# A change to a kernel

A Trainium2 kernel in raw Bass. Each change is traced through the code before it is run; then its result is given, and at the end why.

## The inputs

From the reference program:

~~~python
D_MODEL = 1024
BATCH = 1
SEQ = 1024
DEPTH = 2
DEC_BATCH = 1
DEC_SEQ = 32
PAST_LEN = 128
CHUNK = 64
N_EVEN = (DEPTH + 1) // 2
N_ODD = DEPTH // 2
PLE_DIM = 256
NORM_EPS = 1e-6
NEG_INF = -1e30
CONV_W = 4
A_WIDTH = D_MODEL // 2
A_BLOCKS = 8
A_BLK = A_WIDTH // A_BLOCKS
RG_C = 8.0
B_HEADS = 8
B_KV_HEADS = 2
B_HEAD_DIM = 64
B_GROUPS = B_HEADS // B_KV_HEADS
B_Q = B_HEADS * B_HEAD_DIM
B_KV = B_KV_HEADS * B_HEAD_DIM
WINDOW = 128
WIN_CHUNKS = WINDOW // CHUNK
L0_IN = 2 * A_WIDTH + B_Q + 2 * B_KV
L0_MIX = A_WIDTH + B_Q
C_WIDTH = D_MODEL
C_HEADS = 4
C_HEAD_DIM = C_WIDTH // C_HEADS
C_QK_BLK = 4
L1_IN = 3 * C_WIDTH + 2 * C_HEADS
D_FF = ((8 * D_MODEL + 3 * 256 - 1) // (3 * 256)) * 256
kernel_name = 'hybrid_streaming_rglru_swa_mlstm_step'
~~~

The reference program's inputs, by name, type and shape:

~~~text
x_prompt: float32 [1, 1024, 1024]
x_sample: float32 [1, 32, 1024]
cache_a_conv: float32 [1, 1, 3, 512]
state_a_h: float32 [1, 1, 512]
cache_b_k: float32 [1, 1, 128, 2, 64]
cache_b_v: float32 [1, 1, 128, 2, 64]
cache_c_conv: float32 [1, 1, 3, 1024]
state_c_C: float32 [1, 1, 4, 256, 256]
state_c_n: float32 [1, 1, 4, 256]
state_c_m: float32 [1, 1, 4]
p_prompt: float32 [2, 1, 1024, 256]
p_sample: float32 [2, 1, 32, 256]
norm_mix_g: float32 [2, 1024]
norm_ffn_g: float32 [2, 1024]
final_g: float32 [1024]
ab_w_in: float32 [1, 1024, 1792]
ab_conv_w: float32 [1, 4, 512]
ab_conv_b: float32 [1, 512]
ab_w_r: float32 [1, 8, 64, 64]
ab_b_r: float32 [1, 512]
ab_w_i: float32 [1, 8, 64, 64]
ab_b_i: float32 [1, 512]
ab_lambda: float32 [1, 512]
ab_sinks: float32 [1, 8]
ab_w_out: float32 [1, 1024, 1024]
c_w_in: float32 [1, 1024, 3080]
c_b_gate: float32 [1, 8]
c_conv_w: float32 [1, 4, 1024]
c_conv_b: float32 [1, 1024]
c_w_q: float32 [1, 256, 4, 4]
c_w_k: float32 [1, 256, 4, 4]
c_norm_g: float32 [1, 1024]
c_w_out: float32 [1, 1024, 1024]
ffn_w_in: float32 [2, 1024, 5632]
ffn_w_out: float32 [2, 2816, 1024]
ple_w_proj: float32 [2, 256, 1024]
ple_w_gate: float32 [2, 1024, 1024]
~~~

## The kernel

This version passes the check below. Parts that the changes do not touch are left out, as marked.

~~~python
from contextlib import ExitStack
import numpy as np
import concourse.bass as bass
from concourse import mybir
F32 = mybir.dt.float32
F32R = mybir.dt.float32r
ALU = mybir.AluOpType
ACT = mybir.ActivationFunctionType
AX = mybir.AxisListType
ds = bass.ds
P = 128
D = 1024
KT = D // P
TP, TS = 1024, 32
TOK = TP + TS
NT = 3
TW = TOK // NT
# ... lines 18 to 20 left out
AT = 4
# ... lines 22 to 28 left out
H = 4
# ... lines 30 to 38 left out
B0_FFN = B0_OUT + B_OUT0
B0_PLE = B0_FFN + B_FFN
B1_GATE = B0_PLE + B_PLE
# ... lines 42 to 45 left out
B1_FFN = B1_OUT + 8
B1_PLE = B1_FFN + B_FFN
NBLK = B1_PLE + B_PLE
NW = 4
NRAW = 2
# ... lines 51 to 57 left out
NVEC = (_at + 7) // 8 * 8
# ... lines 59 to 61 left out
        self.eng, self.sem, self.n = eng, sem, 0
# ... lines 63 to 70 left out
def build(nc, I, O):
    with ExitStack() as ctx:
# ... lines 73 to 75 left out
        def sem(name):
            return ctx.enter_context(nc.semaphore(name))
# ... lines 78 to 84 left out
        raw = at("raw", 0, [P, NRAW, KT * P])
        wh = at("wh", o_wh, [P, NW, KT, P], F32R)
# ... lines 87 to 98 left out
        ybuf = at("ybuf", m, [P, KT, TOK])
# ... lines 100 to 111 left out
        seeds = at("seeds", o_vecs + NVEC + 288, [P, 24])
# ... lines 113 to 144 left out
        cols = at("cols", c + 3712, [P, CH, 4, H])
        decay = at("decay", c + 3856, [P, CH, H])
# ... lines 147 to 150 left out
        vb = at("vb", c + 6580, [P, H, HC + 1])
        ob = at("ob", c + 7608, [P, H, HC])
        cs = at("cs", c + 8632, [P, H, 2, HC + 1])
        kw = at("kw", c + 10688, [P, KT, P])
        dw = at("dw", c + 11712, [P, H, P])
        sw = at("sw", c + 12224, [P, H, P])
        hb = at("hb", c + 12736, [P, H, HC])
# ... lines 158 to 160 left out
        iq = at("iq", m + 14784, [P, H, HC + 1])
# ... lines 162 to 167 left out
        vod = nc.dram_tensor("vod", [CH, P, 2 * D], F32, kind="Internal").ap()
        arowd = nc.dram_tensor("arowd", [H, CH * P], F32, kind="Internal").ap()
        raw_landed = [sem(f"raw_landed{i}") for i in range(NRAW)]
# ... lines 171 to 177 stand in the diff
        acc_free = sem("acc_free")
        init_done = sem("init_done")
        vec_in = sem("vec_in")
# ... lines 181 to 189 left out
        lam_exp = sem("lam_exp")
        sp_ready = sem("sp_ready")
# ... lines 192 to 196 left out
        cconv_sent = sem("cconv_sent")
        m_kept = sem("m_kept")
        m_sent = sem("m_sent")
        c_sent = sem("c_sent")
        y_sent = sem("y_sent")
        x_in = sem("x_in")
        xt_in = [sem(f"xt_in{i}") for i in range(NT)]
        sq_ready = sem("sq_ready")
        sq_added = sem("sq_added")
        ss_done = sem("ss_done")
        rt_ready = sem("rt_ready")
        rstd_ready = sem("rstd_ready")
        xt_ready = sem("xt_ready")
# ... lines 210 to 221 left out
        y_ready = sem("y_ready")
# ... lines 223 to 225 left out
        fill_free = sem("fill_free")
# ... lines 227 to 301 left out
        def tail_acc(phase, u):
            return DONE0[phase] + sum(tt < NT - 1 for _, tt in TAIL[phase][SKIP[phase]:u + 1])
        def tail_free(phase, u):
# ... lines 305 to 313 stand in the diff
            return DONE0["in0"] + sum(tt < NT - 1 for _, tt in IN0[:u + 1])
        def in0_read(p):
            return FREE0["in0"] + max(u for u, (q, _) in enumerate(IN0) if q == p) + 1
# ... lines 317 to 320 left out
        def q_filled(n):
            last = (q_cols(n)[0] + q_cols(n)[1] - 1) // TW
            return 4 * last
# ... lines 324 to 343 left out
        def hilo(pe, out, whi, wlo, mhi, mlo, first, last):
            pe.matmul(out, whi, mhi, start=first, stop=False)
            pe.matmul(out, whi, mlo, start=False, stop=False)
            return pe.matmul(out, wlo, mhi, start=False, stop=last)
        @block.sync
        def _(sp):
            for p, b in enumerate((0, 1, 2, 3, 4, 5, 10, 11, 12, 13, 6, 7, 8, 9)):
                sp.wait_ge(raw_free, p + 1)
                sp.dma_start(raw[:, p % NRAW, :], I["wstream"][b]).then_inc(raw_landed[p % NRAW], 16)
                if p == 3:
                    sp.dma_start(ua[:, :, 3 + TP:6 + TP], I["a_conv"]).then_inc(m0_in, 16)
                    sp.dma_start(lbd[:, :, :, :], I["lbd"]).then_inc(m0_in, 16)
                    sp.dma_start(ident[:, :], I["ident"]).then_inc(m0_in, 16)
                    sp.dma_start(kt[:, 9 * P:10 * P], I["kc"]).then_inc(m0_in, 16)
                    sp.dma_start(vtok[:, 9, :], I["vc"]).then_inc(m0_in, 16)
            for i in range(B_IN0 // NRAW, NBLK // NRAW):
# ... lines 360 to 365 stand in the diff
            pool.memset(seeds[:, 1:2], 0.0).then_inc(block_done, NW)
            pool.memset(seeds[:, 2:3], 0.0).then_inc(acc_free, 6)
            pool.memset(seeds[:, 3:4], 0.0).then_inc(down_added, DA)
            pool.memset(seeds[:, 4:5], 0.0).then_inc(silu_done, 2)
            for j, s_ in enumerate((rt_ready, rstd_ready, ss_done, xt_ready, xl_ready, cl_ready, num_read, cup_read,
                                    hb_ready, htr_done, ple_added)):
                pool.memset(seeds[:, 8 + j:9 + j], 0.0).then_inc(s_, 1)
            for j in range(2):
                pool.memset(seeds[:, 20 + j:21 + j], 0.0).then_inc(stage_out[j], 16)
            pool.memset(seeds[:, 6:7], 0.0).then_inc(zero_ready, 1)
            zero = seeds[:, 6:7].to_broadcast([P, KT * P])
            pool.wait_ge(zero_ready, 1)
            later = {B0_FFN + 2: XLN["ffn0"] + KT * NT, B1_FFN + 2: XLN["ffn1"] + KT * NT,
                     B1_GATE + 1: XLN["mix1"] + KT * 2, B1_GATE + 2: XLN["mix1"] + KT * NT}
            for b in range(NBLK):
                j, r = b % NW, b % NRAW
                pool.wait_ge(raw_landed[r], 16 * (b // NRAW + 1))
                pool.wait_ge(block_done, b + 1)
# ... lines 384 to 387 left out
                hi = wh[:, j, :, :].rearrange("p k c -> p (k c)")
                lo = wl[:, j, :, :].rearrange("p k c -> p (k c)")
                if b in ACT_HIGH:
                    pool.wait_ge(high_made, ACT_HIGH.index(b) + 1)
                else:
                    pool.tensor_tensor(hi, raw[:, r, :], zero, ALU.add).then_inc(hi_made, 1)
                    pool.wait_ge(hi_made, b + 1 - sum(a < b for a in ACT_HIGH))
                pool.tensor_tensor(lo, raw[:, r, :], hi.bitcast(F32), ALU.subtract).then_inc(raw_free, 1)
        def split_count(b):
            return b + 1 + NRAW
# ... lines 398 to 400 left out
        def _(pe):
# ... lines 402 to 411 left out
            def tail_phase(phase, b0, ni, xl_at=None, last_chunk=None):
                for u, (j, tt) in enumerate(TAIL[phase]):
# ... lines 414 to 420 left out
                    pe.wait_ge(raw_free, split_count(b0 + j))
                    pe.wait_ge(acc_free, tail_free(phase, u) - 6)
# ... lines 423 to 429 left out
                    mm.then_inc(acc_done if tt < NT - 1 else block_done, 1)
# ... lines 431 to 433 left out
            def dense(slot, b, free, bank0, xl_at=None):
                pe.wait_ge(raw_free, split_count(b))
                for tt in range(NT):
                    pe.wait_ge(acc_free, free + tt + 1)
# ... lines 438 to 443 left out
                    mm.then_inc(acc_done if tt < NT - 1 else block_done, 1)
# ... lines 445 to 558 left out
            def ffn(layer, b0):
                xl_at = XLN[f"ffn{layer}"]
                c0 = FCH * layer
                def up(cx, b, slot0, first=False):
                    for f in range(2):
                        pe.wait_ge(raw_free, split_count(b + 2 * f + 1))
                        for tt in range(NT):
                            pair = 6 * cx + 3 * f + tt
                            if first and f == 0:
                                out = f"out{layer}"
                                last = max(u for u in range(18, 24) if tail_bank(out, u) in (2 * tt, 2 * tt + 1))
# ... lines 570 to 681 left out
            for half in range(2):
                for i in range(0, 2):
                    for pr in range(2):
# ... lines 685 to 688 left out
                        for j in range(CH):
# ... lines 690 to 692 left out
                            pe.wait_ge(acc_free, FREE0["vo1"] - 6 + 9 * pair + j + 1)
# ... lines 694 to 701 left out
                            else:
                                mm.then_inc(block_done, 2)
# ... lines 704 to 730 left out
            def chunk(n, last):
# ... lines 732 to 753 left out
                for h in (2, 3):
                    if n != 1:
                        across(h)
# ... lines 757 to 763 stand in the diff
                        pe.wait_ge(cup_read, 1 + 8 * n + u - 3)
                    pe.matmul(bank((0, 1, 4, 5)[u % 4], HC + 1), kw[:, u, :], vb[:, u // 2, :],
                              start=True, stop=True).then_inc(cup_done, 1)
            pe.wait_ge(acc_free, FREE0["vo1"] + 72)
# ... lines 768 to 779 left out
            ffn(1, B1_FFN)
# ... lines 781 to 783 left out
        def _(dve):
            step = Steps(dve, dve_step)
            def rstd_of(ni, tt):
                g = 3 * ni + tt
                dve.wait_ge(rt_ready, 1 + g + 1)
                dve.reciprocal(rstd[:, tt * TW:(tt + 1) * TW], rt[:, :]).then_inc(rstd_ready, 1)
            def low(ni, tt, k):
                sl = slice(tt * TW, (tt + 1) * TW)
# ... lines 792 to 797 left out
            def add_squares(ni, u):
                sums, sqb = tail_sums(ni)
                tt = TAIL[PHASE[ni]][u][1]
                sl = slice(tt * TW, (tt + 1) * TW)
# ... lines 802 to 804 left out
            def final(tt, k):
                sl = slice(tt * TW, (tt + 1) * TW)
                dve.wait_ge(rstd_ready, 1 + 3 * 4 + tt + 1)
                dve.scalar_tensor_tensor(ybuf[:, k, sl], x[:, k, sl], vec("g_fin", k), rstd[:, sl],
                                         ALU.mult, ALU.mult).then_inc(xt_ready, 1)
            def tail_phase(ni, add):
                skip = SKIP[PHASE[ni]]
# ... lines 812 to 821 stand in the diff
                    if ni < 4 and u >= 17:
                        for k in (0, 1):
# ... lines 824 to 834 stand in the diff
                        low(ni, 1, k)
                    for k in range(KT):
                        low(ni, 2, k)
# ... lines 838 to 844 stand in the diff
                        final(2, k)
            def unit_wait(tt, done, b):
                if tt < NT - 1:
                    dve.wait_ge(acc_done, done)
                else:
                    dve.wait_ge(block_done, done_count(b))
            def tail_unit_wait(phase, b0, u):
# ... lines 852 to 854 left out
                else:
                    dve.wait_ge(block_done, done_count(b0 + j))
            def out_phase(phase, b0, ni, layer):
                def add(u):
                    j, tt = TAIL[phase][u]
                    tail_unit_wait(phase, b0, u)
                    xs = x[:, j, tt * TW:(tt + 1) * TW]
                    dve.tensor_tensor(xs, bank(tail_bank(phase, u)), xs, ALU.add).then_inc(acc_free, 1)
# ... lines 863 to 869 left out
            def ffn(layer):
# ... lines 871 to 882 left out
                def hidden(cx, b, par):
                    def scale(v):
# ... lines 885 to 888 left out
                        else:
                            dve.wait_ge(block_done, done_count(b + 2 * f + 1))
# ... lines 891 to 903 left out
                def add(cx, b, rest=None):
                    for u in range(24):
# ... lines 906 to 910 left out
                        if u % 12 == 11:
                            dve.wait_ge(block_done, done_count(b + u // 12))
# ... lines 913 to 917 left out
                b0 = (B0_FFN, B1_FFN)[layer]
# ... lines 919 to 928 left out
            def ple(layer, b0):
# ... lines 930 to 937 left out
                dve.wait_ge(acc_free, free)
                ni = 2 + 2 * layer
                clear_sums(ni)
                def add(u):
# ... lines 942 to 944 left out
                    dve.tensor_tensor(prod[:, u % 2, :], sig[:, u % 2, :], pp[:, j, sl], ALU.mult).then_inc(acc_free, 1)
                    dve.wait_ge(acc_free, free + u + 1)
                    dve.tensor_tensor(x[:, j, sl], prod[:, u % 2, :], x[:, j, sl], ALU.add).then_inc(ple_added, 1)
                tail_phase(ni, add)
            def log1p(z, e, q, p):
                step(dve.tensor_scalar(z, e, 2.0, None, ALU.add))
                step(dve.reciprocal(z, z))
                step(dve.tensor_tensor(z, z, e, ALU.mult))
                step(dve.tensor_tensor(q, z, z, ALU.mult))
                step(dve.tensor_scalar(p, q, 1.0 / 19.0, None, ALU.mult))
                for d in range(17, 1, -2):
                    step(dve.scalar_tensor_tensor(p, p, 1.0 / d, q, ALU.add, ALU.mult))
                step(dve.scalar_tensor_tensor(p, p, 1.0, z, ALU.add, ALU.mult))
# ... lines 958 to 967 left out
            dve.scalar_tensor_tensor(ab, lam, -1.0, lam, ALU.mult, ALU.max).then_inc(lam_abs, 1)
# ... lines 969 to 977 left out
            def in0_out(u):
                p, tt = IN0[u]
                sl = slice(tt * TW, (tt + 1) * TW)
                if tt < NT - 1:
                    dve.wait_ge(acc_done, in0_done(u))
                else:
                    dve.wait_ge(block_done, done_count(B0_IN + p))
# ... lines 985 to 987 left out
                if p < 5:
                    dst, sample, off = (ua[:, p, :], 6 + TP, 3) if p < 4 else (kt[:, :], 10 * P, P)
                    if tt < NT - 1:
                        dve.tensor_tensor(dst[:, off + tt * TW:off + (tt + 1) * TW], src, r, ALU.mult).then_inc(acc_free, 1)
# ... lines 992 to 997 left out
                    dve.tensor_tensor(dst[:, sample:sample + TS], src[:, LAST:TW], r[:, LAST:TW], ALU.mult).then_inc(acc_free, 1)
                else:
                    dst = vt[:, sl] if p == 5 else ga[:, p - 6, sl] if p < 10 else qt0[:, p - 10, sl]
                    dve.tensor_tensor(dst, src, r, ALU.mult).then_inc(acc_free, 1)
# ... lines 1002 to 1004 left out
            for k in range(KT):
                low(0, 0, k)
# ... lines 1007 to 1012 stand in the diff
            outs(2, 3)
            for k in range(KT):
                low(0, 2, k)
            rstd_of(0, 1)
            input_sum(2)
            outs(4, 5, 6, 7)
            rstd_of(0, 2)
            dve.wait_ge(init_done, 2 + AT + 4)
            dve.wait_ge(m0_in, 16 * 5)
            outs(8)
            def conv(t):
                dve.wait_ge(acc_free, in0_read(t))
# ... lines 1025 to 1031 left out
                        step(ins)
                    else:
                        ins.then_inc(uc_ready, 1)
# ... lines 1035 to 1046 stand in the diff
                l1, l3 = lr1[t % 2], lr3[t % 2]
                dve.tensor_tensor(l3[:, :], l3[:, :], uc[t % 2][:, :], ALU.mult).then_inc(iu_done, 1)
                if t < AT - 1:
# ... lines 1050 to 1065 left out
            dve.wait_ge(h_ready, AT)
            outs(27)
            for t in range(AT):
# ... lines 1069 to 1072 left out
                dve.tensor_tensor(ga[:, t, TP:TOK], ua[:, t, SA:CA], ga[:, t, TP:TOK], ALU.mult).then_inc(y_ready, 1)
            step.wait()
            dve.wait_ge(y_ready, AT)
# ... lines 1076 to 1121 left out
            def y_low(tt):
                sl = slice(tt * TW, (tt + 1) * TW)
                dve.wait_ge(yh_ready, tt + 1)
                dve.tensor_tensor(xl[:, 0:4, sl], ga[:, :, sl], xh[:, 0:4, sl].bitcast(F32),
                                  ALU.subtract).then_inc(mix_low, 1)
# ... lines 1127 to 1130 left out
            def fill_add(f):
                j, tt = TAIL["out0"][f - 8]
                dve.wait_ge(fill_done, 4 + f - 8 + 1)
                if f == 8:
                    dve.wait_ge(x_in, 16)
                xs = x[:, j, tt * TW:(tt + 1) * TW]
                dve.tensor_tensor(xs, bank(7), xs, ALU.add).then_inc(fill_free, 1)
            def fill_out(f):
                j, tt = f % 4, 1 + f // 4
                sl = slice(tt * TW, (tt + 1) * TW)
                if tt < NT - 1:
                    dve.wait_ge(fill_done, f + 1)
                else:
                    dve.wait_ge(block_done, done_count(B0_IN + 10 + j))
                dve.tensor_tensor(qt0[:, j, sl], bank(7), rstd[:, sl], ALU.mult).then_inc(fill_free, 1)
# ... lines 1146 to 1148 left out
            for h in range(2 * NQ):
                if h % 2 == 0 and h // 2 - 1 in LOW_O:
# ... lines 1151 to 1155 left out
                for f in FILL.get(h - 1, ()):
                    if f < 8:
                        fill_out(f)
# ... lines 1159 to 1171 stand in the diff
            ffn(0)
            ple(0, B0_PLE)
            dve.wait_ge(x_saved, 16)
# ... lines 1175 to 1180 left out
            for tt in range(NT):
                unit_wait(tt, DONE0["g1"] + tt + 1, B1_GATE)
                sl = slice(tt * TW, (tt + 1) * TW)
                dve.wait_ge(rstd_ready, 1 + 3 * 2 + tt + 1)
                dve.tensor_tensor(gtmp[0:36, :], ps[0:36, (OFF["g1"] + tt) % 6, 0:TW], rstd[0:36, sl],
                                  ALU.mult).then_inc(acc_free, 1)
                dve.wait_ge(acc_free, FREE0["g1"] + tt + 1)
# ... lines 1188 to 1193 left out
            dve.wait_ge(acc_free, FREE0["g1"] + 3)
            dve.scalar_tensor_tensor(R[2], R[1], -1.0, R[1], ALU.mult, ALU.max).then_inc(fabs_ready, 1)
            dve.wait_ge(fexp_ready, 1)
            log1p(R[3], R[2], R[4], R[5])
# ... lines 1198 to 1219 left out
            dve.wait_ge(acc_free, FREE0["u1"] + 24)
# ... lines 1221 to 1283 left out
            def normalise(h):
                dve.tensor_scalar(hb[:, h, :], hb[:, h, :], st[:, 24 + 2 * h:25 + 2 * h], st[:, 44 + h:45 + h],
                                  ALU.subtract, ALU.mult).then_inc(hb_ready, 1)
# ... lines 1287 to 1289 left out
            def chunk(n, last, nxt):
# ... lines 1291 to 1299 left out
                numerator(1)
                if last is not None:
                    normalised(last)
# ... lines 1303 to 1313 stand in the diff
                                       cols[:, ds(TAKEN[n], 1), 2, :].rearrange("p a h -> p (a h)"), ALU.max))
                step(dve.reciprocal(st[:, 36:40], st[:, 32:36]))
                for u in range(4):
# ... lines 1317 to 1319 left out
                for h in range(H):
                    step.mark(dve.scalar_tensor_tensor(hb[:, h, :], iq[:, h, 0:HC], st[:, 36 + h:37 + h],
                                                       ob[:, h, :], ALU.mult, ALU.mult))
                if nxt is None:
                    for u in range(4, 8):
                        update(n, u)
                else:
                    update(n, 4)
                    update(n, 5)
                    if last is not None:
                        out_low(last)
# ... lines 1331 to 1333 left out
                for h in range(H):
                    step.mark(dve.bn_stats(st[:, 6 * h:6 * h + 6], hb[:, h, :]))
                step.wait()
                if nxt is not None:
                    decays(nxt)
                for h in range(H):
                    dve.bn_aggr(st[:, 24 + 2 * h:26 + 2 * h], st[:, 6 * h:6 * h + 6]).then_inc(var_ready, 1)
                if nxt is not None:
                    weigh(nxt)
                elif last is not None:
                    out_low(last)
# ... lines 1345 to 1353 left out
            for h in range(H):
                normalise(h)
# ... lines 1356 to 1361 left out
        def _(act):
            def squares(tt):
                act.wait_ge(xt_in[tt], 16)
                act.wait_ge(ss_done, 1 + tt)
                sl = slice(tt * TW, (tt + 1) * TW)
                for k in range(KT):
                    act.activation(sqx[:, (KT * tt + k) % 12, :], x[:, k, sl], ACT.Square).then_inc(sq_ready, 1)
            def root(ni, tt):
                g = 3 * ni + tt
                act.wait_ge(ss_done, 1 + g + 1)
                act.wait_ge(rstd_ready, 1 + g)
                act.activation(rt[:, :], bank(6 + tt % 2), ACT.Sqrt, bias=vec("eps"), scale=1.0 / D).then_inc(rt_ready, 1)
            def high(ni, tt, k):
                gname = ("g_mix0", "g_ffn0", "g_mix1", "g_ffn1")[ni]
                sl = slice(tt * TW, (tt + 1) * TW)
                act.activation(xh[:, k, sl], x[:, k, sl], ACT.Copy, scale=vec(gname, k)).then_inc(xh_ready, 1)
            def input_squares(tt):
                sl = slice(tt * TW, (tt + 1) * TW)
                for k in range(KT):
                    n = KT * tt + k
# ... lines 1382 to 1395 stand in the diff
                for k in range(KT):
                    high(0, 2, k)
                root(0, 1)
                input_squares(2)
                root(0, 2)
                act.dma_start(dist[:, :, :], I["dist"]).then_inc(dist_in, 16)
            def square(ni, u, sem, count):
                j, tt = TAIL[PHASE[ni]][u]
                sqb = tail_sums(ni)[1]
                act.wait_ge(sem, count)
# ... lines 1406 to 1416 stand in the diff
                if ni < 4:
                    if u >= 16:
                        for k in (0, 1):
                            high(ni, (u - 16) // 4, 2 * ((u - 16) % 4) + k)
                    if ni != 2 and u in (19, 23):
                        root(ni, (u - 19) // 4)
                    if u == 23:
                        for k in range(KT):
                            high(ni, 2, k)
# ... lines 1426 to 1440 stand in the diff
                        square(ni, u, fill_free, 8 + u + 1)
                    else:
                        square(ni, u, acc_free, tail_free(phase, u))
                    if u in (7, 8):
                        kk = u - 7
                        act.wait_ge(p_in, 16 * (layer + 1))
                        act.activation(ph[:, kk, :], praw[:, kk, :], ACT.Copy).then_inc(ph_ready, 1)
                    tail_norm(ni, u)
            def ffn(layer):
                c0 = FCH * layer
                def hidden(cx, b, par, outs):
                    if outs:
                        act.wait_ge(down_added, DA + 24 * (cx - 1))
                    def high(v):
                        f, tt = v // 3, v % 3
                        act.wait_ge(h32_ready, 6 * cx + v + 1)
                        act.activation(hh[:, par, f, tt * TW:(tt + 1) * TW], tmpb[:, v % 3, :],
                                       ACT.Copy).then_inc(hh_ready, 1)
# ... lines 1459 to 1464 left out
                b0 = (B0_FFN, B1_FFN)[layer]
                act.wait_ge(xl_ready, 1 + XLN[f"ffn{layer}"] + KT * NT)
                hidden(c0, b0, 0, False)
                for i in range(0, FCH // 2):
                    for j in range(2):
                        hidden(c0 + 1 + 2 * i + j, b0 + 4 + 12 * i + 6 * j, (j + 1) % 2, True)
            def ple(layer, b0):
                act.wait_ge(down_added, DA + 24 * FCH * (layer + 1))
                off = OFF[f"proj{layer}"]
                for tt in range(NT):
                    sl = slice(tt * TW, (tt + 1) * TW)
                    for k in range(KT):
                        act.activation(xh[:, k, sl], x[:, k, sl], ACT.Copy).then_inc(xh_ready, 1)
                    for mo in range(KT):
# ... lines 1479 to 1481 left out
                        else:
                            act.wait_ge(block_done, done_count(b0 + 1))
                        act.activation(pp[:, mo, sl], bank((u + off) % 6), ACT.Copy).then_inc(acc_free, 1)
                phase, ni = f"gate{layer}", 2 + 2 * layer
                for u, (j, tt) in enumerate(TAIL[phase]):
                    if tt < NT - 1:
                        act.wait_ge(acc_done, tail_acc(phase, u))
                    else:
                        act.wait_ge(block_done, done_count(b0 + 2 + j))
                    act.wait_ge(acc_free, FREE0[phase] + u - 1)
# ... lines 1492 to 1499 left out
            def unit_wait(tt, done, b):
                if tt < NT - 1:
                    act.wait_ge(acc_done, done)
                else:
                    act.wait_ge(block_done, done_count(b))
            def load_x(tt):
# ... lines 1506 to 1512 stand in the diff
            act.wait_ge(lam_abs, 1)
            act.activation(asmall[:, 0, :], asmall[:, 6, :], ACT.Exp, scale=-1.0).then_inc(lam_exp, 1)
            input_norm()
            def gelu(t):
                act.wait_ge(acc_free, in0_read(6 + t))
                act.activation(ga[:, t, :], ga[:, t, :], ACT.Gelu_apprx_tanh).then_inc(gelu_done, 1)
            def gates(t):
                act.activation(seeds[:, 7:8], seeds[:, 0:1], ACT.Sigmoid)
                if t >= 2:
                    act.wait_ge(h_ready, t - 1)
                for u in range(6):
                    act.wait_ge(gate_done, 6 * t + u + 1)
                    dst, b = ((lr1, "b_r"), (lr3, "b_i"))[u // 3]
                    sl = slice((u % 3) * 353, (u % 3 + 1) * 353)
# ... lines 1527 to 1534 left out
            def root_of_a(t):
                act.wait_ge(et_ready, 2 * t + 2)
                act.wait_ge(iu_done, t + 1)
                act.activation(uc[t % 2][:, :], lr1[t % 2][:, :], ACT.Sqrt, scale=4.0).then_inc(sq4_ready, 1)
            def values(j):
                act.wait_ge(vtr_done, j + 1)
                if j < 2:
                    act.activation(vtok[:, 4 * j + 1:4 * j + 5, :].rearrange("p a d -> p (a d)"), ps[:, 6 + j, :],
                                   ACT.Copy).then_inc(v_ready, 1)
                else:
                    act.activation(vtok[0:TS, 10, :], ps[0:TS, 6, 0:P], ACT.Copy).then_inc(v_ready, 1)
            gates(0)
            act.wait_ge(sp_ready, 2)
            powers_of_a(0)
            root_of_a(0)
            act.wait_ge(aconv_kept, AT)
            act.dma_start(O["a_conv_o"], atail[:, :, :, :].rearrange("p t a j -> p t (a j)")).then_inc(aconv_sent, 16)
            gates(1)
            powers_of_a(1)
# ... lines 1554 to 1566 stand in the diff
            for t in range(AT):
                gelu(t)
            act.wait_ge(h_ready, AT)
            act.activation(asmall[:, 2, :], ua[:, :, TP - 1], ACT.Copy).then_inc(ah_kept, 1)
            act.activation(asmall[:, 3, :], ua[:, :, CA - 1], ACT.Copy).then_inc(ah_kept, 1)
            act.wait_ge(ah_kept, 2)
            act.dma_start(O["a_h_o"], asmall[:, 2:4, :]).then_inc(ah_sent, 16)
# ... lines 1574 to 1581 left out
            def copy_p(h):
# ... lines 1583 to 1587 left out
                if w == P:
                    act.activation(pts[:, :, :].rearrange("p a q -> p (a q)"), src, ACT.Copy).then_inc(pt_out, 1)
                else:
                    act.activation(pts[:, :, 0:w], src.rearrange("p (a q) -> p a q", q=P)[:, :, 0:w],
                                   ACT.Copy).then_inc(pt_out, 1)
            def out_high(n):
# ... lines 1594 to 1596 left out
                dst = xh[:, 4:8, col:col + w] if n in LOW_O else qt0[:, :, col:col + w]
                act.activation(dst, src, ACT.Copy).then_inc(oh_ready, 1)
            def y_high(tt):
                sl = slice(tt * TW, (tt + 1) * TW)
                act.activation(xh[:, 0:4, sl], ga[:, :, sl], ACT.Copy).then_inc(yh_ready, 1)
            exps(0)
            for h in range(2 * NQ):
# ... lines 1604 to 1620 stand in the diff
                    act.wait_ge(s_done, 2 * NQ)
                    act.wait_ge(mix_low, LOW_O012)
                    act.dma_start(x[:, 4:8, :], I["xT"][:, 4:8, :]).then_inc(x_in, 16)
            out_high(NQ - 1)
            act.wait_ge(mix_low, LOW_O[NQ - 1])
            act.dma_start(praw[:, :, :], I["pT"][0]).then_inc(p_in, 16)
# ... lines 1627 to 1629 left out
            act.dma_start(cbd[:, :, :, :], I["cbd"]).then_inc(c_in, 16)
            act.dma_start(sel[:, :, :], I["sel"]).then_inc(c_in, 16)
            act.dma_start(cmask[:, :], I["cmask"]).then_inc(c_in, 16)
            act.wait_ge(x_saved, 16)
            act.wait_ge(xl_ready, 1 + XLN["mix1"] + KT * NT)
            act.dma_start(uu[:, :, 3 + TP:6 + TP], I["c_conv"]).then_inc(c_in, 16)
            act.wait_ge(c_in, 64)
            act.wait_ge(pads_ready, 3)
            def u_out(n, j):
                for tt in range(NT):
# ... lines 1640 to 1642 left out
                    if tt < NT - 1:
                        act.activation(dst[:, 3 + tt * TW:3 + (tt + 1) * TW], src, ACT.Copy).then_inc(acc_free, 1)
                    else:
                        act.activation(dst[:, 3 + tt * TW:3 + TP], src[:, 0:LAST], ACT.Copy)
                        act.activation(dst[:, 6 + TP:6 + TOK], src[:, LAST:TW], ACT.Copy).then_inc(acc_free, 1)
            def row_exps():
                act.wait_ge(rows_log, 1)
                act.activation(rsmall[:, 60:62], rows[:, 3, TP - 1:TOK:TS], ACT.Copy).then_inc(m_kept, 1)
                act.wait_ge(m_kept, 1)
                act.dma_start(arowd, arow[:, :]).then_inc(arow_sent, 16)
                act.dma_start(O["m_o"], rsmall[:, 60:62]).then_inc(m_sent, 16)
# ... lines 1654 to 1662 left out
            act.wait_ge(acc_free, FREE0["u1"] + 24)
            act.activation(seeds[:, 5:6], seeds[:, 0:1], ACT.Copy).then_inc(block_done, 1)
            row_exps()
            act.wait_ge(cols_done, 1)
            act.activation(cols[:, :, :, :].rearrange("p c q h -> p (c q h)"), ps[:, 6, 0:CH * 4 * H],
                           ACT.Copy).then_inc(cols_out, 1)
            act.activation(decay[:, :, :].rearrange("p c h -> p h c"),
                           ps[:, 6, 256:256 + CH * H].rearrange("p (h c) -> p h c", h=H), ACT.Copy).then_inc(cols_out, 1)
            by_token = ps[:, 6, 320:320 + 4 * CH].rearrange("p (c q) -> p c q", q=4)
            act.activation(rcol[:, 0:CH - 1], by_token[:, 0:CH - 1, 0], ACT.Copy).then_inc(cols_out, 1)
            act.activation(rcol[0:TS, CH - 1:CH], by_token[0:TS, CH - 1, 0:1], ACT.Copy).then_inc(cols_out, 1)
            act.wait_ge(cols_out, 4)
            act.dma_start(cs[:, :, :, :], I["c0"]).then_inc(c0_in, 16)
            act.wait_ge(ctail_ready, 2)
            act.dma_start(O["c_conv_o"], ctail[:, :, :, :].rearrange("p t a j -> p t (a j)")).then_inc(cconv_sent, 16)
# ... lines 1678 to 1681 left out
            def vo_out(pair, pr, it, func, j):
# ... lines 1683 to 1685 left out
                else:
                    act.wait_ge(block_done, done_count(B1_VO + 2 * pair + 1))
                act.wait_ge(stage_out[u % 2], 16 + 16 * (CH * it + u // 2))
                act.activation(stage[:, u % 2, :], ps[:, (u + OFF["vo1"]) % 6, 0:2 * P], func,
                               scale=rcol[:, j:j + 1]).then_inc(acc_free, 1)
                act.wait_ge(acc_free, FREE0["vo1"] + CH * pair + j + 1)
# ... lines 1692 to 1699 left out
            def load_v(n):
                act.dma_start(vb[:, :, 0:HC], vod[TAKEN[n], :, 0:D].rearrange("p (h e) -> p h e", h=H)).then_inc(v_in, 16)
# ... lines 1702 to 1704 left out
            def load_o(n):
                act.dma_start(ob[:, :, :], vod[TAKEN[n], :, D:2 * D].rearrange("p (h e) -> p h e", h=H)).then_inc(o_in, 16)
            def keys_queries(n):
                for w, (dst, sc, b0) in enumerate(((ck, HC ** -0.5, 2), (cq, 1.0, 6))):
                    act.wait_ge(qk_done, 2 * n + w + 1)
                    act.activation(dst[:, :, :].rearrange("p a t -> p (a t)"),
                                   ps[:, b0:b0 + 2, :].rearrange("p b t -> p (b t)"),
                                   ACT.Copy, scale=sc).then_inc(qk_out, 1)
# ... lines 1713 to 1731 left out
            def deviation(n):
                act.wait_ge(var_ready, 4 * n + 4)
                act.activation(st[:, 40:44], st[:, 25:32:2], ACT.Sqrt, bias=vec("eps")).then_inc(sd_ready, 1)
            def chunk(n, last, nxt):
# ... lines 1736 to 1747 left out
                if nxt is not None:
# ... lines 1749 to 1753 left out
                    if n == 0:
                        act.dma_start(O["c_o"][1], cs[:, :, :, :]).then_inc(c_sent, 16)
                    act.activation(seeds[:, 7:8], seeds[:, 0:1], ACT.Exp)
# ... lines 1757 to 1764 left out
            act.wait_ge(acc_free, FREE0["vo1"] + 72)
# ... lines 1766 to 1776 left out
            act.dma_start(O["c_o"][0], cs[:, :, :, :]).then_inc(c_sent, 16)
            act.wait_ge(cl_ready, 1 + 2 * CH)
            act.wait_ge(c_sent, 32)
            act.dma_start(praw[:, :, :], I["pT"][1]).then_inc(p_in, 16)
# ... lines 1781 to 1787 stand in the diff
    return v.reshape(-1, P).T
def blocks(w):
    n = w.shape[1] // P
# ... lines 1791 to 1801 left out
_OUT = {"yT": (P, KT, TOK), "a_conv_o": (P, AT, 6), "a_h_o": (P, 2, AT), "k_o": (P, P + TS), "v_o": (P, P + TS),
        "c_conv_o": (P, KT, 6), "c_o": (2, P, H, 2, HC + 1), "m_o": (H, 2)}
def kernel(x_prompt, x_sample, cache_a_conv, state_a_h, cache_b_k, cache_b_v, cache_c_conv, state_c_C, state_c_n,
# ... lines 1805 to 1814 left out
    a["xT"] = feature_major(x_prompt, x_sample)
# ... lines 1816 to 1854 left out
    put("lam", tiles(ab_lambda[0]))
# ... lines 1856 to 1905 left out
~~~

## The check

Each version is built for the chip and then run in the instruction-level simulator with its race detector on. The run must end, and the outputs must be finite and agree with the reference within bounds. A version can fail by a data race, a semaphore race, a deadlock, NaN or inf, wrong values, a read of memory that it has not written, or a refusal by the build. The simulator fills memory that was never written with NaN and refuses most reads of bytes that still belong to an earlier tile.

## Change 1, to the kernel above

~~~diff
--- before.py
+++ after.py
@@ -171,7 +171,7 @@
         raw_free = sem("raw_free")
         hi_made = sem("hi_made")
         high_made = sem("high_made")
-        ACT_HIGH = [b for b0 in (B0_FFN, B1_GATE, B1_FFN) for b in (b0, b0 + 1)]
+        ACT_HIGH = [1, 2, 3] + [b for b0 in (B0_FFN, B1_GATE, B1_FFN) for b in (b0, b0 + 1)]
         zero_ready = sem("zero_ready")
         block_done = sem("block_done")
         acc_done = sem("acc_done")
@@ -305,9 +305,10 @@
             return FREE0[phase] + u - SKIP[phase] + 1
         def tail_bank(phase, u):
             return (OFF[phase] + u - SKIP[phase]) % 6
-        FILL = {0: (3,), 2: (4,), 3: (5,), 4: (6,), 6: (7,), 9: (8,), 10: (9,), 11: (10,), 12: (11,),
-                13: (12,), 14: (13,), 16: (14,), 17: (15,)}
-        LOW_Y, LOW_O012, LOW_O = (1, 2, 4), 5, {3: 3, 4: 6, 5: 7, 6: 8, 7: 9, 8: 10}
+        FILL = {0: (3,), 1: (4,), 2: (5,), 3: (6,), 4: (7,), 8: (8,), 9: (9,), 10: (10,), 11: (11,),
+                13: (12,), 14: (13,), 15: (14,), 16: (15,)}
+        LOW_Y, LOW_O012, LOW_O = (1, 2, 3), 4, {3: 5, 4: 6, 5: 7, 6: 8, 7: 9, 8: 10}
+        Y_AT = {1: 0, 2: 1, 5: 2}
         IN0 = ([(p, tt) for tt in range(NT) for p in range(4)] + [(p, tt) for p in range(4, 10) for tt in range(NT)]
                + [(p, 0) for p in range(10, 14)])
         def in0_done(u):
@@ -360,6 +361,12 @@
                 for j in range(NRAW):
                     sp.wait_ge(raw_free, NRAW * i + j + 1)
                     sp.dma_start(raw[:, j, :], I["wstream"][NRAW * i + j]).then_inc(raw_landed[j], 16)
+            for tt in range(NT):
+                sl = slice(tt * TW, (tt + 1) * TW)
+                for k in range(0, KT, 4):
+                    sp.wait_ge(xt_ready, 1 + KT * tt + k + 4)
+                    sp.dma_start(O["yT"][:, k:k + 4, sl], ybuf[:, k:k + 4, sl]).then_inc(y_sent, 16)
+            sp.wait_ge(y_sent, 16 * NT * 2)
         @block.gpsimd
         def _(pool):
             pool.memset(seeds[:, 0:1], 0.0).then_inc(raw_free, NRAW)
@@ -757,7 +764,7 @@
                     within(h)
                 pe.wait_ge(kw_ready, 4 * n + 4)
                 for u in range(8):
-                    if u == 4 and last is not None:
+                    if u == 2 and last is not None:
                         pe.wait_ge(num_read, 1 + 4 * n + 3)
                         transpose_h(last)
                     if u >= 4:
@@ -812,10 +819,6 @@
                 for u in range(max(skip - 1, 0)):
                     add_squares(ni, u)
                 for u in range(skip, 24):
-                    if ni == 4 and u == 23:
-                        rstd_of(4, 1)
-                        for k in range(3):
-                            final(1, k)
                     add(u)
                     if u >= 1:
                         add_squares(ni, u - 1)
@@ -824,11 +827,14 @@
                             low(ni, (u - 17) // 4, 2 * ((u - 17) % 4) + k)
                         if u == 20 and ni != 2:
                             rstd_of(ni, 0)
-                    if ni == 4 and u == 19:
-                        rstd_of(4, 0)
-                    if ni == 4 and 20 <= u < 23:
-                        for k in range(3 * (u - 20), min(3 * (u - 19), KT)):
+                    if ni == 4 and u in (17, 21):
+                        rstd_of(4, (u - 17) // 4)
+                    if ni == 4 and 18 <= u < 21:
+                        for k in range(3 * (u - 18), min(3 * (u - 17), KT)):
                             final(0, k)
+                    if ni == 4 and u == 22:
+                        for k in range(4):
+                            final(1, k)
                 add_squares(ni, 23)
                 if ni < 4:
                     for k in (6, 7):
@@ -838,7 +844,7 @@
                     for tt in range(0 if ni == 2 else 1, NT):
                         rstd_of(ni, tt)
                 else:
-                    for k in range(3, KT):
+                    for k in range(4, KT):
                         final(1, k)
                     rstd_of(4, 2)
                     for k in range(KT):
@@ -1007,6 +1013,12 @@
             input_sum(0)
             for k in range(KT):
                 low(0, 1, k)
+            dve.wait_ge(lam_exp, 1)
+            log1p(z_, e_, q_, p_)
+            step(dve.tensor_scalar(mx, lam, -1.0, 0.0, ALU.mult, ALU.max))
+            step(dve.scalar_tensor_tensor(mx, p_, 2.0, mx, ALU.mult, ALU.add))
+            dve.tensor_scalar(sp4, mx, 4.0, None, ALU.mult).then_inc(sp_ready, 1)
+            dve.tensor_scalar(sp8, mx, -8.0, None, ALU.mult).then_inc(sp_ready, 1)
             rstd_of(0, 0)
             outs(0, 1)
             input_sum(1)
@@ -1035,12 +1047,6 @@
             between = (((12,), (13,), (14,)), ((15,), (16,), (17,)), ((18,), (19, 20), (21,)), ((22,), (23, 24), (25, 26)))
             conv(0)
             outs(9, 10, 11)
-            dve.wait_ge(lam_exp, 1)
-            log1p(z_, e_, q_, p_)
-            step(dve.tensor_scalar(mx, lam, -1.0, 0.0, ALU.mult, ALU.max))
-            step(dve.scalar_tensor_tensor(mx, p_, 2.0, mx, ALU.mult, ALU.add))
-            dve.tensor_scalar(sp4, mx, 4.0, None, ALU.mult).then_inc(sp_ready, 1)
-            dve.tensor_scalar(sp8, mx, -8.0, None, ALU.mult).then_inc(sp_ready, 1)
             for t in range(AT):
                 dve.wait_ge(uc_ready, t + 1)
                 dve.wait_ge(gate_out, 6 * t + 6)
@@ -1159,13 +1165,10 @@
                     else:
                         fill_add(f)
                 after(h)
+                if h in Y_AT:
+                    y_low(Y_AT[h])
                 if h == 7:
-                    y_low(0)
-                    y_low(1)
-                if h == 8:
-                    y_low(2)
                     first_out_low()
-            fill_add(15)
             out_low(NQ - 1)
             dve.wait_ge(x_in, 16 * 2)
             out_phase("out0", B0_OUT, 1, 0)
@@ -1303,11 +1306,9 @@
                     normalise(0)
                 numerator(2)
                 if last is not None:
-                    normalise(1)
-                    normalise(2)
+                    for h in range(1, H):
+                        normalise(h)
                 numerator(3)
-                if last is not None:
-                    normalise(3)
                 dve.wait_ge(num_read, 1 + 4 * n + 4)
                 step(dve.scalar_tensor_tensor(st[:, 32:36], iq[:, :, HC], -1.0, iq[:, :, HC], ALU.mult, ALU.max))
                 step(dve.tensor_tensor(st[:, 32:36], st[:, 32:36],
@@ -1382,14 +1383,23 @@
                     if n >= 12:
                         act.wait_ge(in_added, (KT - 1) * ((n - 12) // KT) + max((n - 12) % KT, 1))
                     act.activation(sqx[:, n % 12, :], x[:, k, sl], ACT.Square).then_inc(sq_ready, 1)
+            def weight_high(b):
+                act.wait_ge(raw_landed[b % NRAW], 16 * (b // NRAW + 1))
+                act.wait_ge(block_done, b + 1)
+                act.activation(wh[:, b % NW, :, :].rearrange("p k c -> p (k c)"), raw[:, b % NRAW, :],
+                               ACT.Copy).then_inc(high_made, 1)
             def input_norm():
-                act.wait_ge(xt_in[0], 16)
+                weight_high(1)
                 for k in range(KT):
+                    if k % 4 == 0:
+                        act.wait_ge(xt_in[0], 16 * (k // 4 + 1))
                     high(0, 0, k)
                 input_squares(0)
+                weight_high(2)
                 act.wait_ge(xt_in[1], 16)
                 for k in range(KT):
                     high(0, 1, k)
+                weight_high(3)
                 root(0, 0)
                 input_squares(1)
                 act.wait_ge(xt_in[2], 16)
@@ -1406,11 +1416,6 @@
                 if u >= 2:
                     act.wait_ge(sq_added, sums_at(ni, u - 2))
                 act.activation(sqb[:, u % 2, :], x[:, j, tt * TW:(tt + 1) * TW], ACT.Square).then_inc(sq_ready, 1)
-            def weight_high(b):
-                act.wait_ge(raw_landed[b % NRAW], 16 * (b // NRAW + 1))
-                act.wait_ge(block_done, b + 1)
-                act.activation(wh[:, b % NW, :, :].rearrange("p k c -> p (k c)"), raw[:, b % NRAW, :],
-                               ACT.Copy).then_inc(high_made, 1)
             def tail_norm(ni, u):
                 if ni < 4 and u in (20, 21):
                     weight_high((B0_FFN, B1_GATE, B1_FFN)[ni - 1] + u - 20)
@@ -1426,15 +1431,11 @@
                         for tt in range(0 if ni == 2 else 2, NT):
                             root(ni, tt)
                     return
-                if u == 18 or u == 22:
-                    root(4, (u - 18) // 4)
+                if u in (16, 20):
+                    root(4, (u - 16) // 4)
                 if u == 23:
-                    for tt in range(NT):
-                        if tt == 2:
-                            root(4, 2)
-                        act.wait_ge(xt_ready, 1 + KT * (tt + 1))
-                        sl = slice(tt * TW, (tt + 1) * TW)
-                        act.dma_start(O["yT"][:, :, sl], ybuf[:, :, sl]).then_inc(y_sent, 16)
+                    act.activation(seeds[:, 7:8], seeds[:, 0:1], ACT.Sqrt)
+                    root(4, 2)
             def out_phase(phase, ni, layer):
                 for u in range(24):
                     if u < SKIP[phase]:
@@ -1506,7 +1507,8 @@
                 sl = slice(tt * TW, (tt + 1) * TW)
                 act.dma_start(x[:, :, sl], I["xT"][:, :, sl]).then_inc(xt_in[tt], 16)
             act.dma_start(vecs[:, :], I["vecs"]).then_inc(vec_in, 16)
-            load_x(0)
+            for k in (0, 4):
+                act.dma_start(x[:, k:k + 4, 0:TW], I["xT"][:, k:k + 4, 0:TW]).then_inc(xt_in[0], 16)
             act.dma_start(ones[:, :], I["ones"]).then_inc(const_in, 16)
             load_x(1)
             load_x(2)
@@ -1554,13 +1556,13 @@
             root_of_a(1)
             gates(2)
             powers_of_a(2)
+            act.wait_ge(acc_free, in0_read(5))
+            for j in range(3):
+                values(j)
             root_of_a(2)
-            act.wait_ge(acc_free, in0_read(5))
             act.dma_start(O["k_o"][:, 0:P], kt[:, TP:TP + P]).then_inc(kv_sent, 16)
             act.dma_start(O["k_o"][:, P:P + TS], kt[:, 10 * P:10 * P + TS]).then_inc(kv_sent, 16)
             act.dma_start(O["v_o"], vt[:, TOK - P - TS:TOK]).then_inc(kv_sent, 16)
-            for j in range(3):
-                values(j)
             gates(3)
             powers_of_a(3)
             root_of_a(3)
@@ -1604,17 +1606,17 @@
                 if h % 2 == 0 and h >= 2:
                     out_high(h // 2 - 1)
                 copy_p(h)
-                if h == 9:
+                if h == 7:
                     act.wait_ge(mix_low, LOW_Y[2])
                     act.dma_start(x[:, 0:4, :], I["xT"][:, 0:4, :]).then_inc(x_in, 16)
                 if h + 1 < 2 * NQ:
                     exps(h + 1)
+                if h in Y_AT:
+                    act.wait_ge(y_ready, AT)
+                    if Y_AT[h] > 0:
+                        act.wait_ge(fill_free, 4 * Y_AT[h])
+                    y_high(Y_AT[h])
                 if h == 7:
-                    act.wait_ge(y_ready, AT)
-                    y_high(0)
-                    y_high(1)
-                if h == 8:
-                    y_high(2)
                     act.wait_ge(oh_ready, 3)
                     act.activation(xh[:, 4:8, 0:3 * P], qt0[:, :, 0:3 * P], ACT.Copy).then_inc(yh_ready, 1)
                 if h == 16:
@@ -1781,7 +1783,6 @@
             out_phase("out1", 3, 1)
             ffn(1)
             ple(1, B1_PLE)
-            act.wait_ge(y_sent, 16 * NT)
             for s_, n_ in ((aconv_sent, 16), (kv_sent, 48), (ah_sent, 16), (cconv_sent, 16), (m_sent, 16)):
                 act.wait_ge(s_, n_)
 def tiles(v):
~~~

### Trace

1. Inventory in diff order.
 - ACT_HIGH gains 1, 2, 3 (high_made, hi_made, wh, raw).
 - FILL, LOW_Y, LOW_O012 and LOW_O are renumbered, and Y_AT is new (mix_low, fill_free, bank 7).
 - sp gains the six yT stores (xt_ready, y_sent).
 - PE chunk: transpose_h moves to u == 2.
 - DVE tail for ni 4: rstd_of and final come earlier.
 - DVE: the lam log1p block moves before rstd_of(0, 0).
 - DVE h loop: y_low goes by Y_AT, and the closing fill_add(15) is removed.
 - DVE chunk: all normalise calls come before numerator(3).
 - ACT: `weight_high` moves ahead of input_norm, which now calls it for blocks 1, 2 and 3; xt_in[0] waits become 16 and 32.
 - ACT tail: root at 16 and 20, no stores.
 - ACT: the load of x tile 0 is split in two, both incrementing xt_in[0].
 - ACT: values come before root_of_a(2).
 - ACT: the x reload moves to h == 7, and y_high goes by Y_AT.
 - ACT: the final y_sent wait is removed.

2. Weight splits. For b=1 Pool waits `high_made` ≥ 1, b=2 ≥ 2, b=3 ≥ 3; B0_FFN now waits 4, and ACT issues them in that order. For b=0 hi_made ≥ 1; for b=4 it is 5-3=2, and b=4 is the second Pool high. Counts agree. Can ACT overwrite a live slot? Slots 1, 2, 3 are fresh: block_done starts at NW=4, so b+1 = 2, 3, 4 pass. Can SP refill raw under ACT's read? raw_free is raised only by the Pool low part, which follows high_made. Closed.

3. Does that order cycle? weight_high(1) needs SP's p=1, which needs raw_free 2, the initial value. weight_high(2) needs raw_free 3, which Pool block 0 gives. weight_high(3) needs raw_free 4, which is block 1, already served by high_made 1. All three precede root(0,0), so PE's first four units are not starved by ACT waiting on ss_done. No cycle there.

4. The split load. The issuing lines are:
`for k in (0, 4): act.dma_start(x[:, k:k + 4, 0:TW], ...).then_inc(xt_in[0], 16)`.
Nothing stands between the two, so both are in flight at once on one semaphore. The reader is `if k % 4 == 0: act.wait_ge(xt_in[0], 16 * (k // 4 + 1))`: at k=0 the threshold is 16, at k=4 it is 32.

5. Who can meet the threshold 16? Both destinations have 128 partitions, so each DMA spreads over 16 engines, each posting +1. If twelve engines finish DMA A and four of those also finish DMA B, the value is 16 with four shares of A still missing. Does the ACT queue order the completions? The Trainium skill's DMA page says completion is not FIFO per issuing engine, and that with two DMAs in flight on one semaphore a wait for the first's count can pass before the first has landed. Does anything else hold back high(0, 0, 0)? weight_high(1) waits only on raw_landed[1] and block_done, neither of which concerns x. So `act.activation(xh[:, k, sl], x[:, k, sl], ...)` for k=0..3 rests on that ambiguous wait. At k=4 the threshold 32 is the full sum and is sound. Could the wait be harmless because A's data has a second guard? vec_in covers vecs only. The wait at 16 therefore stays open.

6. `raw_landed` has a semaphore per slot, and its next DMA waits for raw_free. m0_in is waited at 16*5 and c_in at 64, full totals. x_in ≥ 16 is met while only the h == 7 load has been issued, since the next comes at h == 16. xt_in is otherwise one semaphore per tile. The new y_sent is waited only at 16*NT*2 = 96, the total of six stores. Only xt_in[0] is split with both in flight.

7. The mix_low renumbering. DVE raises it at h=1, 2, 5 (y_low 0, 1, 2 → 1, 2, 3), at h=7 first_out_low → 4, at h=8 out_low(3) → 5, then h=10, 12, 14, 16 → 6..9, and last → 10. This matches LOW_Y, LOW_O012 and LOW_O.

8. FILL. At h DVE serves FILL[h-1]: f=3 at h=1, f=4..7 at h=2..5, f=8 at h=9, f=15 at h=17. The last is inside range(18), so dropping the closing fill_add(15) loses nothing. y_high(1) at h=2 waits fill_free 4 (f 0..3 done reading tile 1); y_high(2) at h=5 waits 8, and DVE does f=7 before its y_low(2) at h=5. fill_add(8) wants x_in 16 from ACT h=7, which wants mix_low 3 from h=5. The order is acyclic. What x's first half shares with other buffers is not printed.

9. Final stores. xt_ready starts at 1; final(0,·) gives 8 (3+3+2 at u=18..20), final(1, 0..3) at u=22, then 4..7, then tile 2. SP thresholds 5, 9, 13, 17, 21, 25 follow that order. ACT root at u=16 precedes DVE rstd_of at u=17, likewise 20 and 21. PE's issue point for the sums is left out.

10. lam block: ACT's exp to lam_exp precedes input_norm, so the earlier DVE wait is met. values before root_of_a(2) still waits vtr_done. In the chunk, PE at u == 2 waits num_read 1+4n+3, met by numerator(2), and all normalise calls precede numerator(3), so hb_ready does not depend on it. transpose_h's bank is not printed.

11. Weighing: the wait `xt_in[0]` ≥ 16 can be met by increments from either of two unordered DMAs, on every build, and it comes at the start of the kernel. The resulting read of x is also unordered, but the semaphore is the origin and should be reported first. The other places close as far as printed. The remaining doubt is whether the detector treats DMAs of one queue as ordered. Forecast: a semaphore race.

Verdict before the run: it fails with a semaphore race (chance of passing: 17 in 100).

### Result

The version failed with a semaphore race.

~~~text
SemaphoreRace: Activation (I-25443) waits for semaphore $133 xt_in0 >= 16, which can be met by Activation (I-25432) (incremented it to 16) and also by Activation (I-25433) (incremented it to 32): on hardware the wait may pass after either.
~~~

## Trying a fix

Step 5 left this wait open: I-25443 is the k = 0 `act.wait_ge` in `input_norm`, and I-25432 and I-25433 are the two half loads counted to 16 and 32 on `xt_in0` ($133). A repair must give the second half its own semaphore.

~~~diff
--- before.py
+++ after.py
@@ -201,5 +201,5 @@
         y_sent = sem("y_sent")
         x_in = sem("x_in")
-        xt_in = [sem(f"xt_in{i}") for i in range(NT)]
+        xt_in = [sem(f"xt_in{i}") for i in range(NT + 1)]
         sq_ready = sem("sq_ready")
         sq_added = sem("sq_added")
@@ -1393,5 +1393,5 @@
                 for k in range(KT):
                     if k % 4 == 0:
-                        act.wait_ge(xt_in[0], 16 * (k // 4 + 1))
+                        act.wait_ge(xt_in[NT * (k // 4)], 16)
                     high(0, 0, k)
                 input_squares(0)
@@ -1509,5 +1509,5 @@
             act.dma_start(vecs[:, :], I["vecs"]).then_inc(vec_in, 16)
             for k in (0, 4):
-                act.dma_start(x[:, k:k + 4, 0:TW], I["xT"][:, k:k + 4, 0:TW]).then_inc(xt_in[0], 16)
+                act.dma_start(x[:, k:k + 4, 0:TW], I["xT"][:, k:k + 4, 0:TW]).then_inc(xt_in[NT * (k // 4)], 16)
             act.dma_start(ones[:, :], I["ones"]).then_inc(const_in, 16)
             load_x(1)
~~~

The first half counts on `xt_in[0]` and the second on `xt_in[3]`, each incremented once and waited at 16, so neither wait is ambiguous and the split stays. One more semaphore is needed. A left-out reader of `xt_in[0]` would now see only half of the tile. The larger risk is a second fault behind this one, in the renumbered `FILL`, the earlier `x` reload or the moved `transpose_h`, whose banks and overlaps rest on left-out lines. A pass is more likely than not. Chance of passing: 70 in 100.

The patched version passed the check.

The run confirms that one semaphore per half cures the fault; the patched version was not run on a chip. The split load and its overlap stay, no order beyond the two waits is added, and nothing of the change is given up. A semaphore per half is not the only repair, as the try's "must" says: a wait at 32 before k = 0 would also be sound, but would give up the early start on the first half. Of the readers of `xt_in[0]` the forecast names only left-out ones, but the printed `squares(tt)` waits `xt_in[tt]` ≥ 16. No call of it is printed; a call for tile 0 ahead of the wait on `xt_in[3]` would need that wait as well.

## Why change 1 failed

In the original kernel `load_x(0)` was the only printed DMA on `xt_in[0]`, so 16 meant that all of tile 0 had landed.

The rule is in the message and in the Trainium skill's DMA page: a wait below the total of two DMAs in flight on one semaphore can pass before the first has landed. A run on a chip could go wrong: `high(0, 0, 0)` may read parts of `x[:, 0:4, 0:TW]` that have not landed.

The trace in hindsight. The forecast was right, by the right cause. Step 5 decided it, on the increments and thresholds that step 4 found.

Step 2 is false in "raw_free is raised only by the Pool low part": `pool.memset(seeds[:, 0:1], 0.0).then_inc(raw_free, NRAW)` also raises it, by 2. Its conclusion stands, because the refill over blocks 1 to 3 needs raw_free 4 to 6.

The result settles step 11's doubt for this wait: the checker does not treat the increments of these two DMAs of one queue as ordered. Steps 8 to 10 left buffer sharing, the PE sums and the bank of `transpose_h` on unprinted lines. The patched version keeps those parts and passed in the simulator.

To carry over. When one DMA is split into several so that a reader can start early, check that every wait below the semaphore's total can be met only by the DMA it stands for. Two DMAs in flight need a semaphore each when a wait must tell one from the other, even when one engine issues both; a wait for the full total of a shared semaphore is sound.
